# A change to a kernel

A Trainium2 kernel in Tile for eight cores. Each change is traced through the code before it is run; then its result is given, and at the end why.

## The inputs

From the reference program:

~~~python
D_MODEL = 1024
BATCH = 1
SEQ = 1024
DEPTH = 1
D_MIX = D_MODEL
D_CONV = D_MIX // 2
CONV_GROUPS = 8
D_GLA = D_MIX - D_CONV
GLA_HEADS = 4
HEAD_V = D_GLA // GLA_HEADS
HEAD_K = HEAD_V // 2
D_GLA_K = GLA_HEADS * HEAD_K
GATE_RANK = 16
GATE_NORMALIZER = 16.0
CHUNK = 64
D_FF = 2816
CONV_WIDTH = 3
EPS = 1e-6
SPLIT_SIZES = (D_CONV, D_CONV, D_CONV,
               D_GLA_K, D_GLA_K, D_GLA, D_GLA,
               GATE_RANK, GATE_RANK)
D_IN = sum(SPLIT_SIZES)
kernel_name = "hybrid_shortconv_gla_convffn_encoder"
_drawn_inputs = setup_float32
def setup_float32(seed: int = 0) -> dict:
    key = jax.random.key(0)
    ks = jax.random.split(key, 20)
    f32 = jnp.float32
    nrm = lambda k, shape, scale: jax.random.normal(k, shape, f32) * scale
    gain = lambda k, shape: 1.0 + 0.05 * jax.random.normal(k, shape, f32)
    return {
        "x": jax.random.normal(ks[0], (BATCH, SEQ, D_MODEL), f32),
        "norm_mix_pre": gain(ks[1], (DEPTH, D_MODEL)),
        "norm_mix_post": gain(ks[2], (DEPTH, D_MODEL)),
        "norm_ffn_pre": gain(ks[3], (DEPTH, D_MODEL)),
        "norm_ffn_post": gain(ks[4], (DEPTH, D_MODEL)),
        "w_in": nrm(ks[5], (DEPTH, D_MODEL, D_IN), D_MODEL ** -0.5),
        "conv_a": nrm(ks[6], (DEPTH, CONV_WIDTH, D_CONV), CONV_WIDTH ** -0.5),
        "gate_up_fwd": nrm(ks[7], (DEPTH, GATE_RANK, D_GLA_K), GATE_RANK ** -0.5),
        "gate_bias_fwd": nrm(ks[8], (DEPTH, D_GLA_K), 0.1),
        "gate_up_bwd": nrm(ks[9], (DEPTH, GATE_RANK, D_GLA_K), GATE_RANK ** -0.5),
        "gate_bias_bwd": nrm(ks[10], (DEPTH, D_GLA_K), 0.1),
        "gla_head_norm": gain(ks[11], (DEPTH, HEAD_V)),
        "w_out": nrm(ks[12], (DEPTH, D_MIX, D_MODEL), D_MIX ** -0.5),
        "w_up": nrm(ks[13], (DEPTH, D_MODEL, 2 * D_FF), D_MODEL ** -0.5),
        "conv_ffn": nrm(ks[14], (DEPTH, CONV_WIDTH, 2 * D_FF), CONV_WIDTH ** -0.5),
        "w_down": nrm(ks[15], (DEPTH, D_FF, D_MODEL), D_FF ** -0.5),
    }
def setup_float32(seed=0):
    import zlib
    import numpy as np
    out = dict(_drawn_inputs(seed))
    spreads = {}
    factors = {'gate_bias_fwd': 4.621, 'gate_bias_bwd': 4.306}
    for name, (base, spread) in spreads.items():
        noise = np.random.default_rng([zlib.crc32(name.encode()), seed]).standard_normal(out[name].shape)
        drawn = base * np.exp(spread * noise) if base else spread * noise
        out[name] = jnp.asarray(drawn.astype(out[name].dtype))
    for name, factor in factors.items():
        out[name] = (out[name] * factor).astype(out[name].dtype)
    return out
def setup_inputs():
    return {k: jnp.asarray(v).astype(jnp.bfloat16) for k, v in setup_float32(0).items()}
~~~

## The kernel

This version passes the check below.

~~~python
import math
import concourse.bass as bass
from concourse import mybir
from concourse.libnrt import (
    TRN2_NUM_CORES_PER_NODE,
    PhysicalAddress,
    get_dma_mask_from_physical,
    logical_to_physical_core_id,
)
from concourse.kernels.custom_comms.operand import DstId, remote_transfer
BF = mybir.dt.bfloat16
F32 = mybir.dt.float32
ACT = mybir.ActivationFunctionType
OP = mybir.AluOpType
ET = mybir.EngineType
P = 128
T = 1024
D = 1024
KT = 8
DFF = 2816
HF = DFF // 2
NF = HF // P
EPS = 1e-6
OWN = 130
OWX = 132
def input_shard_spec():
    return {
        "gate_up_fwd": (None, None, ("core_a", "core_b")),
        "gate_up_bwd": (None, None, ("core_a", "core_b")),
        "gate_bias_fwd": (None, ("core_a", "core_b")),
        "gate_bias_bwd": (None, ("core_a", "core_b")),
    }
class Peers:
    def __init__(self, arm):
        self.r = arm.logical % 8
        self.base = arm.logical - self.r
        self.par = arm.node_id_4 & 1
        self.me = arm.pa.phys
    def phys(self, r):
        return logical_to_physical_core_id(self.base + r, self.par, trn_type="TRN2")
    def mask(self, r):
        return get_dma_mask_from_physical(self.me, self.phys(r))
    def mask_from(self, a, b):
        return get_dma_mask_from_physical(self.phys(a), self.phys(b))
    def send(self, r, mask, sem, src, dst):
        pa = PhysicalAddress.from_phys(self.phys(r))
        return remote_transfer(
            dst_ids=[DstId(rid=pa.rid, pnc=pa.pnc)],
            dma_engine_mask=mask,
            remote_sem=sem.sem,
            src=src,
            dst=dst,
        )
    def spread(self, n=2):
        taken, masks = 0, {}
        order = sorted(range(8), key=lambda d: bin(self.mask(d)).count("1"))
        for d in order:
            free = self.mask(d) & ~taken
            mine = [e for e in range(16) if free >> e & 1][:n]
            assert len(mine) == n
            masks[d] = sum(1 << e for e in mine)
            taken |= masks[d]
        return masks
def kernel(tc, ins, outs):
    nc = tc.nc
    x = ins["x"][0]
    w_in = ins["w_in"][0]
    w_out = ins["w_out"][0]
    w_up = ins["w_up"][0]
    w_down = ins["w_down"][0]
    out = outs[0][0]
    groups = [list(range(8))]
    pid = nc.partition_id()
    head = pid // 2
    u = pid % 2
    import contextlib
    with contextlib.ExitStack() as st:
        st.enter_context(nc.allow_low_precision("bf16 operands"))
        st.enter_context(nc.allow_non_contiguous_dma("weight column slices"))
        const = st.enter_context(tc.sbuf_pool(name="const", bufs=1))
        wts = st.enter_context(tc.sbuf_pool(name="wts", bufs=1))
        act = st.enter_context(tc.sbuf_pool(name="act", bufs=1))
        work = st.enter_context(tc.sbuf_pool(name="work", bufs=2))
        psum = st.enter_context(tc.psum_pool(name="ps", bufs=8))
        def ps(shape, dt=F32):
            return psum.tile(shape, dt, tag="ps", name="ps")
        mst = contextlib.ExitStack()
        mix = mst.enter_context(tc.sbuf_pool(name="mix", bufs=1))
        def after(inst, other):
            tc.add_manual_dep(
                inst.ins, other.ins.name,
                mybir.DependencyInfo(mybir.DependencyClass.Sync, mybir.DependencyReason.DATA),
                reason="bounded prefetch",
            )
        xts = []
        for i in range(8):
            if i == 4:
                xw = act.tile([P, D], BF, name="xw")
                nc.sync.dma_start(out=xw[:], in_=x[bass.ds(pid * P, P), :])
            xt = mix.tile([P, D], BF, tag="xt", bufs=8, name="xt")
            nc.sync.dma_start(out=xt[:], in_=x[i * P:(i + 1) * P, :])
            xts.append(xt)
        prowA = const.tile([10, P], BF, name="prowA")
        wr = mix.tile([P, KT, 224], BF, tag="wr", name="wr")
        w_in_k = w_in.rearrange("(k p) c -> p k c", p=P)
        nc.scalar.dma_start(out=prowA[0:8, :], in_=ins["norm_mix_pre"][0].rearrange("(k p) -> k p", p=P))
        nc.scalar.dma_start(out=wr[:, :, 0:64], in_=w_in_k[:, :, bass.ds(pid * 64 + 2048, 64)])
        nc.scalar.dma_start(out=wr[:, :, 64:96], in_=w_in_k[:, :, 3072:3104])
        nc.scalar.dma_start(out=wr[:, :, 96:160], in_=w_in_k[:, :, bass.ds(head * 64 + 1536, 64)])
        nc.scalar.dma_start(out=wr[:, :, 160:224], in_=w_in_k[:, :, bass.ds(head * 64 + 1792, 64)])
        nc.scalar.preload_act_table_set("natural_log_exp_and_others")
        warm = mix.tile([P, D], BF, tag="junk", bufs=1, name="junk")
        nc.vector.memset(warm[:], 0.0)
        wps = ps([P, 512])
        for _ in range(10):
            nc.tensor.matmul(wps[:], warm[:, 0:P], warm[:, 0:512], start=True, stop=True)
        ident = const.tile([P, P], BF, name="ident")
        nc.gpsimd.memset(ident[:], 1.0)
        nc.gpsimd.affine_select(
            out=ident[:], in_=ident[:], pattern=[[1, P]], compare_op=OP.is_equal,
            fill=0.0, base=0, channel_multiplier=-1,
        )
        prow = const.tile([96, P], BF, name="prow")
        gup = const.tile([32, P], BF, name="gup")
        nc.gpsimd.memset(gup[:], 0.0)
        gp = nc.gpsimd
        gp.dma_start(out=prowA[8:9, 0:64], in_=ins["gate_bias_fwd"][0:1, :])
        gp.dma_start(out=prowA[8:9, 64:128], in_=ins["gate_bias_bwd"][0:1, :])
        gp.dma_start(out=gup[0:16, 0:64], in_=ins["gate_up_fwd"][0])
        gp.dma_start(out=gup[16:32, 64:128], in_=ins["gate_up_bwd"][0])
        gp.dma_start(out=prowA[9:10, :], in_=ins["gla_head_norm"][0:1, :])
        w2 = wts.tile([P, KT, 2048], BF, tag="wbig", name="w2")
        for c0, s0 in ((0, 512), (512, 1024), (1024, 0), (1536, 2560)):
            for hh in range(2):
                nc.sync.dma_start(
                    out=w2[:, :, c0 + 256 * hh:c0 + 256 * hh + 256],
                    in_=w_in_k[:, :, s0 + 256 * hh:s0 + 256 * hh + 256],
                )
        cf = ins["conv_ffn"][0]
        nc.sync.dma_start(out=prow[66:78, :], in_=ins["conv_a"][0].rearrange("t (k p) -> (t k) p", p=P))
        nc.sync.dma_start(out=prow[78:86, :], in_=ins["norm_mix_post"][0].rearrange("(k p) -> k p", p=P))
        nc.sync.dma_start(out=prow[86:94, :], in_=ins["norm_ffn_pre"][0].rearrange("(k p) -> k p", p=P))
        for t in range(3):
            nc.sync.dma_start(out=prow[11 * t:11 + 11 * t, :], in_=cf[t, bass.ds(u * HF, HF)].rearrange("(k p) -> k p", p=P))
            nc.sync.dma_start(out=prow[33 + 11 * t:44 + 11 * t, :], in_=cf[t, bass.ds(u * HF + DFF, HF)].rearrange("(k p) -> k p", p=P))
        gpost = const.tile([P, D], BF, name="gpost")
        nc.sync.dma_start(out=gpost[:], in_=ins["norm_ffn_post"][0:1, :].broadcast_to([P, D]))
        wo = wts.tile([P, KT, D], BF, tag="wmid", name="wo")
        wo_v = w_out.rearrange("(k p) c -> p k c", p=P)
        pieces = []
        for k2 in range(8):
            pieces.append(nc.sync.dma_start(out=wo[:, k2:k2 + 1, :], in_=wo_v[:, k2:k2 + 1, :]))
        wug = wts.tile([P, KT, HF], BF, name="wug")
        wuv = wts.tile([P, KT, HF], BF, name="wuv")
        w_up_k = w_up.rearrange("(k p) c -> p k c", p=P)
        def bounded(inst, n=3):
            after(inst, pieces[-n])
            pieces.append(inst)
        held = []
        for c0 in range(0, HF, 256):
            n = min(256, HF - c0)
            for wt, o0 in ((wug, 0), (wuv, DFF)):
                d_ = nc.sync.dma_start(out=wt[:, :, c0:c0 + n], in_=w_up_k[:, :, bass.ds(u * HF + (o0 + c0), n)])
                bounded(d_)
                if len(pieces) == 15:
                    held.append(d_)
        ones_d = const.tile([P, P], BF, name="ones_d")
        nc.vector.memset(ones_d[:], 1.0 / D)
        ones_e = const.tile([P, P], BF, name="ones_e")
        nc.vector.memset(ones_e[:], 1.0 / P)
        sgn = const.tile([P, 2], F32, name="sgn")
        nc.vector.memset(sgn[0:64, 0:1], 1.0 / 16)
        nc.vector.memset(sgn[64:128, 0:1], -1.0 / 16)
        nc.vector.memset(sgn[0:64, 1:2], -1.0 / 16)
        nc.vector.memset(sgn[64:128, 1:2], 1.0 / 16)
        epsc = const.tile([P, 1], F32, name="epsc")
        nc.vector.memset(epsc[:], EPS)
        mhalf = const.tile([P, 1], F32, name="mhalf")
        nc.vector.memset(mhalf[:], -0.5)
        lnq = const.tile([P, 1], F32, name="lnq")
        nc.vector.memset(lnq[:], math.log(0.125))
        g_pre_t = const.tile([P, 8], F32, name="g_pre_t")
        g_pre = g_pre_t[:]
        pB = const.tile([P, 2], F32, name="pB")
        bias = pB[:, 0:1]
        hnorm = pB[:, 1:2]
        def gpre():
            ptp = ps([P, 8], BF)
            nc.tensor.transpose(ptp[:], prowA[0:8, :], ident[0:8, 0:8])
            nc.vector.tensor_copy(g_pre_t[:], ptp[:])
        def biases():
            ptb = ps([P, 10], BF)
            nc.tensor.transpose(ptb[:], prowA[:], ident[0:10, 0:10])
            nc.vector.tensor_copy(pB[:], ptb[:, 8:10])
        def rsqrt1(dst, src):
            nc.gpsimd.tensor_scalar(dst, src, EPS, 0.0, OP.add, OP.add)
            nc.gpsimd.tensor_tensor(dst, dst, mhalf[:], OP.pow)
        def rsqrt(dst, src, eps, tmp=None):
            t_ = dst if tmp is None else tmp
            nc.scalar.activation(t_, src, ACT.Ln, bias=epsc[:] if eps else 0.0)
            nc.scalar.activation(dst, t_, ACT.Exp, scale=-0.5)
        o_got = act.tile([P, 4, OWN], BF, name="o_got")
        h2 = act.tile([P, KT, OWN], BF, name="h2")
        g_got = act.tile([P, NF, P], BF, name="g_got")
        cst = st.enter_context(contextlib.ExitStack())
        cc = cst.enter_context(
            tc.collective(replica_groups=groups, shared_outs=[o_got[:], h2[:], g_got[:]], sems=3)
        )
        s_o, s_h, s_g = cc.sems
        def arms():
            return tc.SwitchCoreId([ET.Pool], n=TRN2_NUM_CORES_PER_NODE)
        wa = wts.tile([P, KT, 352], BF, name="wa")
        def wv():
            nc.vector.tensor_tensor(
                wa[:, :, 0:96], wr[:, :, 0:96], g_pre.unsqueeze(2).broadcast_to([P, KT, 96]), OP.mult)
        def wqk():
            for a in range(2):
                nc.gpsimd.tensor_tensor(
                    wa[:, :, 96 + 128 * a:224 + 128 * a].rearrange("p k (d f) -> p k d f", d=2),
                    wr[:, :, 96 + 64 * a:160 + 64 * a].unsqueeze(2).broadcast_to([P, KT, 2, 64]),
                    g_pre.unsqueeze(2).unsqueeze(3).broadcast_to([P, KT, 2, 64]), OP.mult)
        xT = act.tile([P, KT, T + 4], BF, tag="xT", name="xT")
        nc.vector.memset(xT[:, :, 0:2], 0.0)
        nc.vector.memset(xT[:, :, T + 2:T + 4], 0.0)
        ms = const.tile([P, 9], F32, name="ms")
        rs = const.tile([P, 9], F32, name="rs")
        vtok = mix.tile([P, 8, 64], BF, name="vtok")
        lrT = mix.tile([32, T + 1], BF, name="lrT")
        nc.vector.memset(lrT[:, 0:1], 0.0)
        X = mix.tile([P, T], F32, name="X")
        Xc = X[:].rearrange("p (c t) -> p c t", t=P)
        q_in = mix.tile([P, T], BF, name="q_in")
        k_in = mix.tile([P, T], BF, name="k_in")
        ktok = mix.tile([P, 8, P], BF, name="ktok")
        lnx = const.tile([P, 9], F32, name="lnx")
        qk = [None] * 4
        lrps = [None] * 2
        vls = [None] * 8
        lrts = [None] * 8
        def stats(i, eng=nc.scalar):
            src = xts[i] if i < 8 else xw
            vec = eng is nc.vector
            junk = mix.tile([P, D], BF, tag="junkv" if vec else "junk", bufs=1, name="junk")
            if vec:
                nc.vector.scalar_tensor_tensor(junk[:], src[:], 1.0 / D, src[:], OP.mult, OP.mult, accum_out=ms[:, i:i + 1])
            else:
                nc.scalar.activation(junk[:], src[:], ACT.Square, scale=1.0 / 32, accum_out=ms[:, i:i + 1])
        def roots(i, n=1):
            rsqrt(rs[:, i:i + n], ms[:, i:i + n], EPS, tmp=lnx[:, i:i + n])
        def transp(i):
            xt = xts[i]
            tp = ps([P, KT, P], BF)
            for k in range(KT):
                nc.tensor.transpose(tp[:, k, :], xt[:, k * P:(k + 1) * P], ident[:])
            nc.vector.tensor_copy(xT[:, :, 2 + i * P:2 + (i + 1) * P], tp[:])
        def vlm(i):
            vl = ps([P, 96])
            for k in range(KT):
                nc.tensor.matmul(vl[:], xT[:, k, 2 + i * P:2 + (i + 1) * P], wa[:, k, 0:96], start=k == 0, stop=k == KT - 1)
            vls[i] = vl
        def lrt_(i):
            lrt = mix.tile([P, 32], BF, tag="lrt", bufs=3, name="lrt")
            nc.scalar.activation(lrt[:], vls[i][:, 64:96], ACT.Copy, scale=rs[:, i:i + 1])
            lrts[i] = lrt
        def vt(i):
            nc.vector.tensor_scalar(vtok[:, i, :], vls[i][:, 0:64], rs[:, i:i + 1], rs[:, i:i + 1], OP.mult, OP.mult)
        def lrm(i):
            hf = i // 4
            if i % 4 == 0:
                lrps[hf] = ps([32, 512], BF)
            nc.tensor.transpose(lrps[hf][:, (i % 4) * P:(i % 4 + 1) * P], lrts[i][:], ident[:])
            if i % 4 == 3:
                nc.scalar.copy(lrT[:, 1 + hf * 512:1 + (hf + 1) * 512], lrps[hf][:])
        def qkm(hf, a, k0, k1):
            if k0 == 0:
                qk[2 * hf + a] = ps([P, 512])
            for k in range(k0, k1):
                nc.tensor.matmul(
                    qk[2 * hf + a][:], wa[:, k, 96 + 128 * a:224 + 128 * a],
                    xT[:, k, 2 + hf * 512:2 + (hf + 1) * 512], start=k == 0, stop=k == KT - 1)
        pres = [None] * 2
        eqk = [None] * 2
        def prem(hf):
            pre = ps([P, 512])
            nc.tensor.matmul(pre[0:64, :], gup[:, 0:64], lrT[:, 1 + hf * 512:513 + hf * 512], start=True, stop=True)
            nc.tensor.matmul(pre[64:128, :], gup[:, 64:128], lrT[:, hf * 512:512 + hf * 512], start=True, stop=True)
            pres[hf] = pre
        abs_, mns = [None] * 2, [None] * 2
        def gate_act(hf):
            ab = mix.tile([P, 512], F32, tag="ab", bufs=2, name="ab")
            nc.scalar.activation(ab[:], pres[hf][:], ACT.Abs, bias=bias)
            nc.scalar.activation(ab[:], ab[:], ACT.Exp, scale=-1.0)
            nc.scalar.activation(ab[:], ab[:], ACT.Ln, bias=1.0)
            abs_[hf] = ab
        def gate_min(hf):
            mn = mix.tile([P, 512], F32, tag="mn", bufs=2, name="mn")
            nc.vector.tensor_scalar(mn[:], pres[hf][:], bias, 0.0, OP.add, OP.min)
            mns[hf] = mn
        def gate_scan(hf):
            sl = slice(hf * 512, (hf + 1) * 512)
            mn = mns[hf]
            nc.vector.tensor_tensor_scan(
                X[:, sl], mn[:], abs_[hf][:], 0.0 if hf == 0 else X[:, 511:512], OP.add, OP.subtract)
            dd = mn[:].rearrange("p (c t) -> p c t", t=P)
            nc.vector.tensor_tensor(
                dd, Xc[:, 4 * hf:4 * hf + 4, :],
                Xc[:, 4 * hf:4 * hf + 4, 64:65].broadcast_to([P, 4, P]), OP.subtract,
            )
        def gate_exp(hf):
            eq = mix.tile([P, 512], BF, tag="ee", bufs=3, name="eq")
            ek = mix.tile([P, 512], BF, tag="ee", bufs=3, name="ek")
            nc.scalar.activation(ek[:], mns[hf][:], ACT.Exp, scale=sgn[:, 1:2])
            nc.scalar.activation(eq[:], mns[hf][:], ACT.Exp, scale=sgn[:, 0:1], bias=lnq[:])
            eqk[hf] = (eq, ek)
        def kscaled(hf):
            sl = slice(hf * 512, (hf + 1) * 512)
            eq, ek = eqk[hf]
            nc.vector.tensor_tensor(k_in[:, sl], qk[2 * hf + 1][:], ek[:], OP.mult)
        def qscaled(hf):
            sl = slice(hf * 512, (hf + 1) * 512)
            eq, ek = eqk[hf]
            nc.vector.tensor_tensor(q_in[:, sl], qk[2 * hf][:], eq[:], OP.mult)
        def ktm(hf):
            kt = ps([P, 4, P], BF)
            for c in range(4):
                nc.tensor.transpose(kt[:, c, :], k_in[:, (4 * hf + c) * P:(4 * hf + c + 1) * P], ident[:])
            nc.scalar.copy(ktok[:, 4 * hf:4 * hf + 4, :], kt[:])
        am = mix.tile([P, 2, 8, P], BF, tag="wr", name="am")
        scs = {}
        def scm(hf, d):
            sc = ps([P, 4, P])
            for c in range(4):
                cs = slice((4 * hf + c) * P, (4 * hf + c + 1) * P)
                nc.tensor.matmul(sc[:, c, :], k_in[64 * d:64 * d + 64, cs], q_in[64 * d:64 * d + 64, cs], start=True, stop=True)
            scs[hf, d] = sc
        def amc(hf, d):
            dst = am[:, d, 4 * hf:4 * hf + 4, :]
            if d == 0:
                nc.scalar.copy(dst, scs[hf, d][:])
            else:
                nc.vector.tensor_copy(dst, scs[hf, d][:])
            sg = 1 if d == 0 else -1
            nc.gpsimd.affine_select(
                out=dst, in_=dst, pattern=[[0, 4], [sg, P]], compare_op=OP.is_ge,
                fill=0.0, base=0, channel_multiplier=-sg,
            )
        hO = act.tile([P, KT, OWX], BF, name="hO")
        xo = act.tile([P, KT, OWX], BF, name="xo")
        xwn = mix.tile([P, D], BF, tag="xt", bufs=8, name="xt")
        def own_scale():
            nc.vector.tensor_scalar(xwn[:], xw[:], rs[:, 8:9], 0.0, OP.mult, OP.add)
        def own_T():
            tp = ps([P, KT, P], BF)
            for k in range(KT):
                nc.tensor.transpose(tp[:, k, :], xwn[:, k * P:(k + 1) * P], ident[:])
            return tp
        def own_evac(tp):
            nc.vector.tensor_tensor(
                hO[:, :, 2:130], tp[:], g_pre.unsqueeze(2).broadcast_to([P, KT, P]), OP.mult)
        xh = const.tile([P, KT, 2, 2], BF, name="xh")
        sqh = const.tile([P, KT, 4], BF, name="sqh")
        Rh = const.tile([P, 4], F32, name="Rh")
        def halo():
            nc.gpsimd.tensor_copy(xh[:, :, 0, :], xT[:, :, bass.ds(pid * P, 2)])
            nc.gpsimd.tensor_copy(xh[:, :, 1, :], xT[:, :, bass.ds(pid * P + 130, 2)])
            xf = xh[:].rearrange("p k a b -> p k (a b)")
            nc.gpsimd.tensor_tensor(sqh[:], xf, xf, OP.mult)
            nc.gpsimd.tensor_tensor(xf, xf, g_pre.unsqueeze(2).broadcast_to([P, KT, 4]), OP.mult)
        def halo_root():
            mh = ps([P, 4])
            for k in range(KT):
                nc.tensor.matmul(mh[:], ones_d[:], sqh[:, k, :], start=k == 0, stop=k == KT - 1)
            rsqrt(Rh[:], mh[:], EPS)
        def halo_fin():
            nc.gpsimd.tensor_tensor(hO[:, :, 0:2], xh[:, :, 0, :], Rh[:, 0:2].unsqueeze(1).broadcast_to([P, KT, 2]), OP.mult)
            nc.gpsimd.tensor_tensor(hO[:, :, 130:132], xh[:, :, 1, :], Rh[:, 2:4].unsqueeze(1).broadcast_to([P, KT, 2]), OP.mult)
        arg = const.tile([P, 2, 8], F32, name="arg")
        fac = const.tile([P, 2, 8], F32, name="fac")
        dec = const.tile([P, 8], F32, name="dec")
        kvs = mix.tile([P, 8, 64], F32, tag="ab", bufs=2, name="ab")
        sp = mix.tile([P, 8, 64], BF, name="sp")
        osb = mix.tile([P, 8, OWN], BF, tag="junkv", bufs=1, name="junk")[0:64, :, :]
        def args():
            nc.gpsimd.tensor_tensor(arg[0:64, 0, 1:8], Xc[0:64, 1:8, 64], Xc[0:64, 0:7, 127], OP.subtract)
            nc.gpsimd.tensor_tensor(arg[64:128, 0, 0:7], Xc[64:128, 0:7, 64], Xc[64:128, 1:8, 0], OP.subtract)
            nc.gpsimd.tensor_tensor(arg[0:64, 1, :], Xc[0:64, :, 127], Xc[0:64, :, 64], OP.subtract)
            nc.gpsimd.tensor_tensor(arg[64:128, 1, ::-1], Xc[64:128, :, 0], Xc[64:128, :, 64], OP.subtract)
        def facs():
            nc.scalar.activation(fac[:], arg[:], ACT.Exp, scale=sgn[:, 0:1])
        def decs():
            nc.gpsimd.tensor_tensor(dec[0:64, :], fac[0:64, 0, :], fac[0:64, 1, :], OP.mult)
            nc.gpsimd.tensor_tensor(dec[64:128, :], fac[64:128, 0, ::-1], fac[64:128, 1, :], OP.mult)
        kvh = []
        def kvm(hf):
            if hf == 0:
                kvh.append(ps([P, 8, 64]))
            kv = kvh[0]
            for c in range(4 * hf, 4 * hf + 4):
                nc.tensor.matmul(kv[0:64, c, :], ktok[:, c, 0:64], vtok[:, c, :], start=True, stop=True)
                nc.tensor.matmul(kv[64:128, 7 - c, :], ktok[:, c, 64:128], vtok[:, c, :], start=True, stop=True)
        def states(fill):
            kv = kvh[0]
            nc.vector.tensor_tensor(kvs[:], kv[:], fac[:, 1, :].unsqueeze(2).broadcast_to([P, 8, 64]), OP.mult)
            for n in range(1, 7):
                nc.vector.scalar_tensor_tensor(kvs[:, n, :], kvs[:, n - 1, :], dec[:, n:n + 1], kvs[:, n, :], OP.mult, OP.add)
                if n < 5:
                    spc(n - 1)
                fill(2)
            nc.vector.tensor_tensor(
                sp[0:64, 5:8, :], kvs[0:64, 4:7, :], fac[0:64, 0, 5:8].unsqueeze(2).broadcast_to([64, 3, 64]), OP.mult)
            nc.vector.tensor_tensor(
                sp[64:128, 0:3, :], kvs[64:128, 6:3:-1, :], fac[64:128, 0, 0:3].unsqueeze(2).broadcast_to([64, 3, 64]), OP.mult)
        def spc(n):
            nc.scalar.mul(sp[0:64, n + 1, :], kvs[0:64, n, :], fac[0:64, 0, n + 1:n + 2])
            nc.scalar.mul(sp[64:128, 6 - n, :], kvs[64:128, n, :], fac[64:128, 0, 6 - n:7 - n])
        ops_ = [None] * 2
        def om(hf):
            op = ps([64, 4, P])
            for c in range(4):
                cc_ = 4 * hf + c
                nc.tensor.matmul(op[:, c, :], vtok[:, cc_, :], am[:, 0, cc_, :], start=c == 0, stop=False, skip_group_check=True)
                nc.tensor.matmul(op[:, c, :], vtok[:, cc_, :], am[:, 1, cc_, :], start=False, stop=False, skip_group_check=True)
            ops_[hf] = op
        def oi(hf):
            op = ops_[hf]
            for c in range(4):
                cc_ = 4 * hf + c
                cs = slice(cc_ * P, (cc_ + 1) * P)
                nc.tensor.matmul(op[:, c, :], sp[:, cc_, :], q_in[:, cs], start=False, stop=True, skip_group_check=True)
        def oc(hf):
            op = ops_[hf]
            if hf == 0:
                nc.scalar.copy(osb[0:64, 0:4, 1:129], op[:])
                nc.vector.tensor_copy(osb[0:64, 1:5, 0], op[:, :, 127])
                nc.vector.tensor_copy(osb[0:64, 0:3, 129], op[:, 1:4, 0])
            else:
                nc.vector.tensor_copy(osb[0:64, 4:8, 1:129], op[:])
                nc.scalar.copy(osb[0:64, 5:8, 0], op[:, 0:3, 127])
                nc.scalar.copy(osb[0:64, 3:7, 129], op[:, :, 0])
        yT = act.tile([P, KT, OWN], BF, name="yT")
        cv = act.tile([P, 4, 3, OWX], BF, name="cv")
        mcv = act.tile([P, 4, OWX], F32, name="mcv")
        ya = act.tile([P, 4, OWN], F32, name="ya")
        sgo = act.tile([P, 4, OWN], BF, name="sgo")
        pT = const.tile([P, 94], F32, name="pT")
        pgs = [None] * 2
        egs = [None] * 2
        def params():
            ptp2 = ps([P, 94], BF)
            nc.tensor.transpose(ptp2[:], prow[0:94, :], ident[0:94, 0:94])
            nc.vector.tensor_copy(pT[:], ptp2[:])
        def convm(j):
            pj = ps([P, 3, OWX])
            for a in range(3):
                c0 = 512 * a + j * P
                for k in range(KT):
                    nc.tensor.matmul(pj[:, a, :], w2[:, k, c0:c0 + P], hO[:, k, :], start=k == 0, stop=k == KT - 1)
            nc.scalar.copy(cv[:, j, :, :], pj[:])
            nc.gpsimd.tensor_tensor(mcv[:, j, :], cv[:, j, 0, :], cv[:, j, 1, :], OP.mult)
        def convd(j):
            w = [pT[:, 66 + 4 * t + j:67 + 4 * t + j] for t in range(3)]
            nc.vector.tensor_scalar(ya[:, j, :], mcv[:, j, 1:131], w[1], 0.0, OP.mult, OP.add)
            nc.vector.scalar_tensor_tensor(ya[:, j, :], mcv[:, j, 0:130], w[0], ya[:, j, :], OP.mult, OP.add)
            nc.vector.scalar_tensor_tensor(ya[:, j, :], mcv[:, j, 2:132], w[2], ya[:, j, :], OP.mult, OP.add)
        def convf():
            nc.vector.tensor_tensor(yT[:, 0:4, :], ya[:], cv[:, :, 2, 1:131], OP.mult)
        def gom(j2):
            pg = ps([P, 2, OWN])
            for jj in range(2):
                c0 = 1536 + (2 * j2 + jj) * P
                for k in range(KT):
                    nc.tensor.matmul(pg[:, jj, :], w2[:, k, c0:c0 + P], hO[:, k, 1:131], start=k == 0, stop=k == KT - 1)
            pgs[j2] = pg
        def goa(j2):
            eg = work.tile([P, 2, OWN], F32, tag="eg", bufs=2, name="eg")
            nc.scalar.activation(eg[:], pgs[j2][:], ACT.Abs)
            nc.scalar.activation(eg[:], eg[:], ACT.Exp, scale=-1.0)
            nc.scalar.activation(eg[:], eg[:], ACT.Ln, bias=1.0)
            egs[j2] = eg
        def gob(j2):
            eg, pg = egs[j2], pgs[j2]
            nc.vector.scalar_tensor_tensor(eg[:], pg[:], 0.0, eg[:], OP.min, OP.subtract)
            nc.scalar.activation(eg[:], eg[:], ACT.Exp)
            nc.vector.scalar_tensor_tensor(sgo[:, 2 * j2:2 * j2 + 2, :], eg[:], hnorm, pg[:], OP.mult, OP.mult)
        def warmup(n):
            wt_ = ps([P, 512])
            for _ in range(n):
                nc.tensor.matmul(wt_[:], ident[:], wa[:].rearrange("p k c -> p (k c)")[:, 0:512], start=True, stop=True)
        V, A = nc.vector, nc.scalar
        with tc.manual_schedule(engines={ET.PE, ET.Activation, ET.DVE, ET.Pool}):
            transp(0)
            gpre()
            wv()
            stats(0)
            transp(1)
            stats(1, V)
            stats(2)
            vlm(0)
            transp(2)
            wqk()
            vlm(1)
            roots(0, 2)
            lrt_(0)
            lrt_(1)
            transp(3)
            stats(4)
            vt(0)
            vt(1)
            stats(3, V)
            vlm(2)
            lrm(0)
            transp(4)
            vlm(3)
            lrm(1)
            roots(2, 2)
            lrt_(2)
            lrt_(3)
            stats(6)
            transp(5)
            vt(2)
            vt(3)
            vlm(4)
            lrm(2)
            lrm(3)
            stats(5, V)
            transp(6)
            roots(4, 2)
            vlm(5)
            lrt_(4)
            stats(7)
            transp(7)
            lrt_(5)
            vt(4)
            vlm(6)
            vt(5)
            vlm(7)
            roots(6, 2)
            qkm(0, 1, 0, 4)
            lrm(4)
            lrm(5)
            lrt_(6)
            lrt_(7)
            qkm(0, 1, 4, 8)
            stats(8)
            roots(8, 1)
            lrm(6)
            lrm(7)
            vt(6)
            vt(7)
            nc.gpsimd.memset(arg[:], 0.0)
            nc.gpsimd.memset(sp[:], 0.0)
            nc.gpsimd.memset(osb[0:64, 0, 0:1], 0.0)
            nc.gpsimd.memset(osb[0:64, 7, OWN - 1:OWN], 0.0)
            halo()
            biases()
            prem(0)
            gate_act(0)
            gate_min(0)
            prem(1)
            gate_act(1)
            own_scale()
            otp = own_T()
            halo_root()
            halo_fin()
            gate_scan(0)
            gate_min(1)
            qkm(0, 0, 0, 8)
            gate_exp(0)
            gate_scan(1)
            args()
            nc.gpsimd.tensor_copy(xo[:], xT[:, :, bass.ds(pid * P, OWX)])
            sq = mix.tile([P, KT, OWX], BF, tag="junk", bufs=1, name="junk")
            qkm(1, 1, 0, 8)
            kscaled(0)
            qscaled(0)
            gate_exp(1)
            facs()
            decs()
            qkm(1, 0, 0, 8)
            ktm(0)
            scm(0, 0)
            scm(0, 1)
            amc(0, 0)
            kscaled(1)
            amc(0, 1)
            qscaled(1)
            own_evac(otp)
            nc.gpsimd.tensor_tensor(sq[:], xo[:], xo[:], OP.mult)
            kvm(0)
            ktm(1)
            scm(1, 0)
            scm(1, 1)
            kvm(1)
            amc(1, 0)
            amc(1, 1)
            convm(0)
            params()
            g_post, g_ffn = pT[:, 78:86], pT[:, 86:94]
            ones_x = const.tile([P, KT, P], BF, name="ones_x")
            ones_z = const.tile([P, KT, P], BF, name="ones_z")
            ms0 = const.tile([P, OWN], F32, name="ms0")
            emr = const.tile([P, OWN], BF, name="emr")
            gpf = const.tile([P, KT], F32, name="gpf")
            xog = act.tile([P, KT, OWN], BF, name="xog")
            side = []
            for m in range(KT):
                side.append((ones_x[:, m, :], ones_d[:], g_post[:, m:m + 1], 2.0))
                side.append((ones_z[:, m, :], ones_d[:], g_post[:, m:m + 1], g_post[:, m:m + 1]))
            def fill(n):
                for _ in range(min(n, len(side))):
                    dst, src, a, b = side.pop(0)
                    nc.vector.tensor_scalar(dst, src, a, b, OP.mult, OP.mult)
            states(fill)
            nc.gpsimd.tensor_tensor(gpf[:], g_post, g_ffn, OP.mult)
            convm(1)
            om(0)
            om(1)
            convd(0)
            msp = ps([P, OWX])
            for k in range(KT):
                nc.tensor.matmul(msp[:], ones_d[:], sq[:, k, :], start=k == 0, stop=k == KT - 1)
            nc.scalar.copy(ms0[:], msp[:, 1:131])
            nc.gpsimd.tensor_scalar(emr[:], ms0[:], EPS, EPS, OP.add, OP.mult)
            gom(0)
            goa(0)
            oi(0)
            oi(1)
            oc(0)
            oc(1)
            for arm in arms():
                pe = Peers(arm)
                masks = pe.spread()
                hh, uu = pe.r // 2, pe.r % 2
                cc.remote_dma_fused([
                    pe.send(d, masks[d], s_o, osb[0:64, d, :], o_got[64 * uu:64 * uu + 64, hh, :]) for d in range(8)
                ])
            gom(1)
            convd(1)
            gob(0)
            goa(1)
            convm(2)
            gob(1)
            convm(3)
            convd(2)
            for dst, src, a, b in side:
                nc.gpsimd.tensor_scalar(dst, src, a, b, OP.mult, OP.mult)
            side.clear()
            for m in range(KT):
                nc.gpsimd.tensor_scalar(xog[:, m, :], xo[:, m, 1:131], g_ffn[:, m:m + 1], 0.0, OP.mult, OP.add)
            cc.wait_inc(s_o, 16, acquire=[o_got[:]])
            osq = act.tile([P, 4, OWN], BF, name="osq")
            og = act.tile([P, 4, OWN], BF, name="og")
            rh = act.tile([P, 4, OWN], BF, name="rh")
            osq_i = nc.vector.tensor_tensor(osq[:], o_got[:], o_got[:], OP.mult)
            after(held[0], osq_i)
            convd(3)
            convf()
            nc.vector.tensor_tensor(og[:], o_got[:], sgo[:], OP.mult)
            lts = []
            for j2 in range(2):
                pm = ps([P, 2, OWN])
                for jj in range(2):
                    nc.tensor.matmul(pm[:, jj, :], ones_e[:], osq[:, 2 * j2 + jj, :], start=True, stop=False)
                    nc.tensor.matmul(pm[:, jj, :], ones_e[:], emr[:], start=False, stop=True)
                lt = work.tile([P, 2, OWN], F32, tag="lt", name="lt")
                rsqrt(rh[:, 2 * j2:2 * j2 + 2, :], pm[:], 0.0, tmp=lt[:])
                nc.vector.tensor_tensor(
                    yT[:, 4 + 2 * j2:6 + 2 * j2, :], og[:, 2 * j2:2 * j2 + 2, :], rh[:, 2 * j2:2 * j2 + 2, :], OP.mult)
            zps = []
            grp = ((0, 3), (3, 3), (6, 2))
            for g0, gn in grp:
                zp = ps([P, 3, OWN])
                for m in range(gn):
                    for k in range(4):
                        nc.tensor.matmul(zp[:, m, :], wo[:, k, (g0 + m) * P:(g0 + m + 1) * P], yT[:, k, :], start=m == 0 and k == 0, stop=False, skip_group_check=True)
                zps.append(zp)
        mst.close()
        ffn = st.enter_context(tc.sbuf_pool(name="ffn", bufs=1, reuse_waits="tile"))
        zg = ffn.tile([P, KT, OWN], BF, name="zg")
        zf = ffn.tile([P, KT, OWN], BF, name="zf")
        zq = ffn.tile([P, KT, OWN], BF, name="zq")
        xz = ffn.tile([P, KT, OWN], BF, name="xz")
        with tc.manual_schedule(engines={ET.PE, ET.Activation, ET.DVE, ET.Pool}):
            def zfe(i):
                g0, gn = grp[i]
                gs = slice(g0, g0 + gn)
                nc.vector.tensor_tensor(zf[:, gs, :], zps[i][:, 0:gn, :], gpf[:, gs].unsqueeze(2).broadcast_to([P, gn, OWN]), OP.mult)
            for (g0, gn), zp in zip(grp, zps):
                for m in range(gn):
                    for k in range(4, KT):
                        nc.tensor.matmul(zp[:, m, :], wo[:, k, (g0 + m) * P:(g0 + m + 1) * P], yT[:, k, :], start=False, stop=k == KT - 1, skip_group_check=True)
                gs = slice(g0, g0 + gn)
                nc.scalar.activation(zq[:, gs, :], zp[:, 0:gn, :], ACT.Square)
                nc.vector.tensor_tensor(xz[:, gs, :], zp[:, 0:gn, :], xo[:, gs, 1:131], OP.mult)
                if g0 == 0:
                    zfe(0)
            zfe(1)
            zfe(2)
            s1, s2, s3 = ps([P, OWN]), ps([P, OWN]), ps([P, OWN])
            for g0, gn in grp:
                for m in range(g0, g0 + gn):
                    nc.tensor.matmul(s1[:], ones_d[:], zq[:, m, :], start=m == 0, stop=m == KT - 1)
                for m in range(g0, g0 + gn):
                    nc.tensor.matmul(s3[:], ones_z[:, m, :], zq[:, m, :], start=m == 0, stop=m == KT - 1)
                for m in range(g0, g0 + gn):
                    nc.tensor.matmul(s2[:], ones_x[:, m, :], xz[:, m, :], start=m == 0, stop=m == KT - 1)
            rz = const.tile([P, OWN], F32, name="rz")
            lnz = const.tile([P, OWN], F32, name="lnz")
            rzb = const.tile([P, OWN], BF, name="rzb")
            rsqrt(rz[:], s1[:], EPS, tmp=lnz[:])
            nc.scalar.activation(rzb[:], lnz[:], ACT.Exp, scale=-0.5)
            s0 = const.tile([P, OWN], F32, name="s0")
            def zstep(eng, a, b, add):
                if add:
                    eng.tensor_tensor(zf[:, a:b, :], zf[:, a:b, :], xog[:, a:b, :], OP.add)
                else:
                    eng.tensor_tensor(zf[:, a:b, :], zf[:, a:b, :], rzb[:].unsqueeze(1).broadcast_to([P, b - a, OWN]), OP.mult)
            nc.vector.tensor_tensor(s0[:], s3[:], rz[:], OP.mult)
            zstep(nc.gpsimd, 6, 8, False)
            zstep(nc.gpsimd, 6, 8, True)
            zstep(nc.vector, 0, 3, False)
            nc.vector.tensor_tensor(s0[:], s0[:], s2[:], OP.add)
            zstep(nc.vector, 3, 6, False)
            nc.vector.tensor_tensor(s0[:], s0[:], rz[:], OP.mult)
            zstep(nc.vector, 0, 3, True)
            nc.vector.tensor_tensor(s0[:], s0[:], ms0[:], OP.add)
            rx = const.tile([P, OWN], BF, name="rx")
            lnr = const.tile([P, OWN], F32, name="lnr")
            rsqrt(rx[:], s0[:], EPS, tmp=lnr[:])
            warmup(6)
            zstep(nc.vector, 3, 6, True)
            h2o = ffn.tile([P, KT, OWN], BF, name="h2o")
            for a in range(2):
                ks = slice(4 * a, 4 * a + 4)
                nc.vector.tensor_tensor(h2o[:, ks, :], zf[:, ks, :], rx[:].unsqueeze(1).broadcast_to([P, 4, OWN]), OP.mult)
            for g0, gn in grp:
                zp = zps[g0 // 3]
                for m in range(gn):
                    zg_last = nc.scalar.mul(zg[:, g0 + m, :], zp[:, m, :], g_post[:, g0 + m:g0 + m + 1])
            nc.scalar.preload_act_table_set("silu_and_others")
        x2 = ffn.tile([P, KT, P], BF, name="x2")
        for arm in arms():
            pe = Peers(arm)
            cc.remote_dma_fused([pe.send(pe.r ^ 1, pe.mask(pe.r ^ 1), s_h, h2o[:], h2[:])])
        cc.wait_inc(s_h, 16, acquire=[h2[:]])
        wda = wts.tile([P, 16, D], BF, tag="wbig", name="wda")
        wdb = wts.tile([P, 6, D], BF, tag="wmid", name="wdb")
        def wd(k):
            return wda[:, k, :] if k < 16 else wdb[:, k - 16, :]
        for k in range(2 * NF):
            first = u * HF + k * P if k < NF else HF - u * HF + (k - NF) * P
            d_ = nc.sync.dma_start(out=wd(k), in_=w_down[bass.ds(first, P), :])
            bounded(d_, 4)
            if k == 0:
                after(d_, zg_last)
        g_own = ffn.tile([P, NF, P], BF, name="g_own")
        g_oth = ffn.tile([P, NF, P], BF, name="g_oth")
        ups = {}
        def up_own(i, half):
            wt = (wug, wuv)[half]
            up = ps([P, 2, OWN])
            for k in range(KT):
                nc.tensor.matmul(up[:, 0, :], wt[:, k, i * P:(i + 1) * P], h2o[:, k, :], start=k == 0, stop=k == KT - 1, skip_group_check=True)
            ups[i, half] = up
        def up_peer(i, half):
            wt = (wug, wuv)[half]
            up = ups[i, half]
            for k in range(KT):
                nc.tensor.matmul(up[:, 1, :], wt[:, k, i * P:(i + 1) * P], h2[:, k, :], start=k == 0, stop=k == KT - 1, skip_group_check=True)
        for i in range(3):
            for half in range(2):
                up_own(i, half)
        for i in range(NF):
            us = []
            for half in range(2):
                if i >= 3:
                    up_own(i, half)
                up_peer(i, half)
                up = ups[i, half]
                b0 = 33 * half + i
                w = [pT[:, b0 + 11 * t:b0 + 11 * t + 1] for t in range(3)]
                cu = ffn.tile([P, 2, P], F32, tag="cu%d" % half, bufs=2, name="cu")
                nc.scalar.activation(cu[:], up[:, :, 1:129], ACT.Copy, scale=w[1])
                nc.vector.scalar_tensor_tensor(cu[:], up[:, :, 0:128], w[0], cu[:], OP.mult, OP.add)
                nc.vector.scalar_tensor_tensor(cu[:], up[:, :, 2:130], w[2], cu[:], OP.mult, OP.add)
                us.append(cu)
            sg_ = ffn.tile([P, 2, P], F32, tag="sg", bufs=2, name="sg")
            silu_last = nc.scalar.activation(sg_[:], us[0][:], ACT.Silu)
            pool_ = nc.vector if i == NF - 1 else nc.gpsimd
            g_last = pool_.tensor_tensor(g_oth[:, i, :], sg_[:, 1, :], us[1][:, 1, :], OP.mult)
            pool_.tensor_tensor(g_own[:, i, :], sg_[:, 0, :], us[1][:, 0, :], OP.mult)
            if i == 0:
                g_first = g_last
            if i in (3, 7, 10):
                a = {3: 0, 7: 4, 10: 8}[i]
                for arm in arms():
                    pe = Peers(arm)
                    cc.remote_dma_fused([
                        pe.send(pe.r ^ 1, pe.mask(pe.r ^ 1), s_g, g_oth[:, a:i + 1, :], g_got[:, a:i + 1, :])
                    ])
        cc.wait_inc(s_g, 48, acquire=[g_got[:]])
        x2t = ffn.tile([P, D], BF, name="x2t")
        x2_i = nc.gpsimd.tensor_tensor(x2[:], zg[:, :, 1:129], rzb[:, 1:129].unsqueeze(1).broadcast_to([P, KT, P]), OP.mult)
        after(x2_i, g_first)
        xp = ps([P, D], BF)
        for m in range(KT):
            nc.tensor.transpose(xp[:, m * P:(m + 1) * P], x2[:, m, :], ident[:])
        nc.vector.tensor_tensor(x2t[:], xp[:], xw[:], OP.add)
        cst.close()
        all_a = ffn.tile([P, 3, D], BF, name="all_a")
        all_b = ffn.tile([P, 4, D], BF, name="all_b")
        for t_ in (all_a, all_b):
            after(nc.gpsimd.memset(t_[:].rearrange("p a b -> p (a b)").bitcast(F32), 0.0), g_first)
        cc = cst.enter_context(tc.collective(replica_groups=groups, shared_outs=[all_a[:], all_b[:]], sems=2))
        s_f, s_f2 = cc.sems
        with tc.issue_after(silu_last.ins):
            nc.scalar.preload_act_table_set("natural_log_exp_and_others")
        y2 = [ps([P, 512]) for _ in range(2)]
        m2 = const.tile([P, 4], F32, name="m2")
        r2 = const.tile([P, 2], F32, name="r2")
        yg = ffn.tile([P, D], BF, name="yg")
        fin = ffn.tile([P, D], BF, name="fin")
        for k0 in (0, NF):
            for hf in range(2):
                for k in range(k0, k0 + NF):
                    src = g_own[:, k, :] if k < NF else g_got[:, k - NF, :]
                    nc.tensor.matmul(y2[hf][:], src, wd(k)[:, hf * 512:(hf + 1) * 512], start=k == 0, stop=k == 2 * NF - 1)
        for i in range(2):
            junk = ffn.tile([P, 512], F32, tag="junk2", bufs=2, name="junk2")
            nc.scalar.activation(junk[:], y2[i][:], ACT.Square, scale=1.0 / 32, accum_out=m2[:, i:i + 1])
        nc.vector.tensor_tensor(yg[:, 0:512], y2[0][:], gpost[:, 0:512], OP.mult)
        nc.vector.tensor_tensor(m2[:, 3:4], m2[:, 0:1], m2[:, 1:2], OP.add)
        rsqrt(r2[:, 0:1], m2[:, 3:4], EPS, tmp=r2[:, 1:2])
        nc.vector.tensor_tensor(yg[:, 512:1024], y2[1][:], gpost[:, 512:1024], OP.mult)
        nc.scalar.mul(yg[:, 512:1024], yg[:, 512:1024], r2[:, 0:1])
        nc.vector.tensor_scalar(yg[:, 0:512], yg[:, 0:512], r2[:, 0:1], 0.0, OP.mult, OP.add)
        for hf in range(2):
            sl = slice(hf * 512, (hf + 1) * 512)
            nc.vector.tensor_tensor(fin[:, sl], yg[:, sl], x2t[:, sl], OP.add)
        for arm in arms():
            pe = Peers(arm)
            if pe.r != 0:
                cc.remote_dma_fused([
                    pe.send(0, pe.mask(0), s_f if pe.r < 4 else s_f2, fin[:],
                            all_a[:, pe.r - 1, :] if pe.r < 4 else all_b[:, pe.r - 4, :])
                ])
            else:
                cc.wait_entry_barrier(synchronizes=[])
        for q, sem in ((0, s_f), (1, s_f2)):
            for arm in arms():
                pe = Peers(arm)
                if pe.r == 0:
                    n = sum(bin(pe.mask_from(a, 0)).count("1") for a in range(max(1, 4 * q), 4 * q + 4))
                    cc.wait_inc(sem, n, acquire=[(all_a, all_b)[q][:]])
        ov = out.rearrange("(r p) f -> p r f", p=P)
        nc.sync.dma_start(out=ov[:, 0, :], in_=fin[:])
        nc.sync.dma_start(out=ov[:, 1:4, :], in_=all_a[:])
        nc.sync.dma_start(out=ov[:, 4:8, :], in_=all_b[:])
~~~

## The check

Each version is built for the chip and then run in the instruction-level simulator with its race detector on. The run must end, and the outputs must be finite and agree with the reference within bounds. A version can fail by a data race, a semaphore race, a deadlock, NaN or inf, wrong values, a read of memory that it has not written, or a refusal by the build. The simulator fills memory that was never written with NaN and refuses most reads of bytes that still belong to an earlier tile. Tile gives a tile its slot at its first write; tiles of one tag take their slots in the order in which the code first writes them, while other ready work may be reordered; a deadlock over slots is found when the kernel is built. The race detector takes semaphore waits and drains, with what follows from them, as order. Queue order serves between TensorE's matmuls and transposes, except in the row-tile case below; on another engine it does not order a compute instruction's write after an earlier compute instruction's read, whatever the distance. It also counts as data races, when nothing orders them, two engines on one PSUM bank and 32-partition quadrant, reads included; two matmuls from different row tiles of one tiling mode into one bank and quadrant; and two Pool instructions in which different Q7 cores both read or both write the same 16 partitions, the cores being counted from each operand's start partition. A wait on an engine's compute instruction covers its earlier compute instructions. Most reads of SBUF or PSUM bytes last written under another tensor's name are refused, padding included.

## Change 1, to the kernel above

~~~diff
--- before.py
+++ after.py
@@ -162,7 +162,7 @@
             for wt, o0 in ((wug, 0), (wuv, DFF)):
                 d_ = nc.sync.dma_start(out=wt[:, :, c0:c0 + n], in_=w_up_k[:, :, bass.ds(u * HF + (o0 + c0), n)])
                 bounded(d_)
-                if len(pieces) == 15:
+                if len(pieces) == 14:
                     held.append(d_)
         ones_d = const.tile([P, P], BF, name="ones_d")
         nc.vector.memset(ones_d[:], 1.0 / D)
@@ -240,7 +240,7 @@
         def stats(i, eng=nc.scalar):
             src = xts[i] if i < 8 else xw
             vec = eng is nc.vector
-            junk = mix.tile([P, D], BF, tag="junkv" if vec else "junk", bufs=1, name="junk")
+            junk = mix.tile([P, D], BF, tag="junkv" if vec and i < 8 else "junk", bufs=1, name="junk")
             if vec:
                 nc.vector.scalar_tensor_tensor(junk[:], src[:], 1.0 / D, src[:], OP.mult, OP.mult, accum_out=ms[:, i:i + 1])
             else:
@@ -526,6 +526,8 @@
             transp(6)
             roots(4, 2)
             vlm(5)
+            biases()
+            prem(0)
             lrt_(4)
             stats(7)
             transp(7)
@@ -541,30 +543,28 @@
             lrt_(6)
             lrt_(7)
             qkm(0, 1, 4, 8)
-            stats(8)
-            roots(8, 1)
             lrm(6)
             lrm(7)
             vt(6)
             vt(7)
+            gate_act(0)
+            gate_min(0)
             nc.gpsimd.memset(arg[:], 0.0)
             nc.gpsimd.memset(sp[:], 0.0)
             nc.gpsimd.memset(osb[0:64, 0, 0:1], 0.0)
             nc.gpsimd.memset(osb[0:64, 7, OWN - 1:OWN], 0.0)
             halo()
-            biases()
-            prem(0)
-            gate_act(0)
-            gate_min(0)
             prem(1)
             gate_act(1)
-            own_scale()
-            otp = own_T()
+            stats(8, V)
+            roots(8)
+            qkm(0, 0, 0, 8)
             halo_root()
             halo_fin()
             gate_scan(0)
             gate_min(1)
-            qkm(0, 0, 0, 8)
+            own_scale()
+            otp = own_T()
             gate_exp(0)
             gate_scan(1)
             args()
~~~

### Trace

1. The diff, hunk by hunk.
 - `held` picks the piece at `len(pieces) == 14` instead of 15 (sync queue weight DMAs).
 - `stats` on VectorE with i = 8 takes tag "junk" instead of "junkv".
 - `biases()` and `prem(0)` move up to just after `vlm(5)` (a bank for `ptb`, one for `pre`).
 - `stats(8)` moves to VectorE after `gate_act(1)`, followed by `roots(8)`. `gate_act(0)`, `gate_min(0)` move ahead of the Pool memsets. `qkm(0, 0, 0, 8)` moves ahead of `halo_root()`. `own_scale()` and `own_T()` move after `gate_min(1)`.

2. Held piece. `pieces` has 8 entries from `wo`; c0 runs 0, 256, ..., 1280, two DMAs each, so lengths go 9 to 20. Length 14 is the `wuv` piece at c0 = 512; length 15 was `wug` at c0 = 768. Exactly one piece matches, so `held[0]` exists. `after(held[0], osq_i)` makes that DMA wait for `osq_i`. Can `osq_i` need anything behind it on the sync queue? It needs `o_got`, hence `oi`, `osb`, q/k/v and `xT`; `x`, `w2`, `prow`, `gpost` and `wo` are all issued earlier. The `wug` and `wuv` pieces behind it are read only by `up_own` and `up_peer`, and the `w_down` loads by the `y2` matmuls, all after the exchange. No cycle forms.

3. Early `prem(0)`. It reads `lrT[:, 1:513]` and `lrT[:, 0:512]`. Column 0 comes from the memset; columns 1 to 512 from the copy in `lrm(3)`, where i % 4 == 3 and hf = 0. `lrm(3)` stands before `stats(5, V)`, hence before `vlm(5)`. The later copy in `lrm(7)` writes 513 to 1024, disjoint. `gup` has its memset and two DMAs before. All bytes read are written.

4. Early `biases()`. It transposes `prowA[:]`, ten rows: 0-7 from the scalar DMA, 8 in two halves, 9 from `gla_head_norm`. All precede in the code. `pB` is written by the VectorE copy before `gate_act(0)` and `gate_min(0)` read `bias`.

5. PSUM slots, 8 of tag "ps". Does the long life of `pre0` exhaust them? Tiles whose release lies later in the code:
 - at `pre0`: vl4, vl5, pre0 = 3 (`ptb` is released by its copy);
 - at tp7: vl4, vl5, pre0, tp7 = 4;
 - at vl7: pre0, vl6, vl7, with vl4 and vl5 released by `vt(4)`, `vt(5)`;
 - at `lrps[1]`: pre0, vl6, vl7, qk1, lrps1 = 5;
 - at pre1: qk1, pre1 = 2, since `gate_act(0)` and `gate_min(0)` now stand before it;
 - at qk0: qk1, pre1, qk0 = 3; at `mh`: 4; at `otp`: qk1, qk0, otp = 3;
 - at the scores: otp, qk3, qk2, sc00, sc01 = 5, the same set as before.
 The peak stays under 8, so no PE write waits on a release behind itself.

6. Tag "junkv", bufs=1. `osb` lives here and is first written by its memset, now before `stats(8, V)`. Would the statistics tile queue behind `osb`, which lives until the send? The expression `vec and i < 8` is False at i = 8, so it takes "junk". The last "junkv" user before `osb` is `stats(5, V)`, earlier in the code.

7. Tag "junk", bufs=1. Order of first writes: warm, ACT statistics, `stats(7)`, now `stats(8, V)`, then `sq`. `sq` is written after `own_evac`, so the VectorE tile is released by then. The VectorE write waits for ACT's `stats(7)`, which depends on nothing later. The slot keeps the size of `sq`, 2112 B.

8. Value of `ms[:, 8]`. The ACT form squares x/32, giving x²/1024 summed; the VectorE form sums x·(1/D)·x with D = 1024. Equal, with an fp32 accumulator. `roots(8)` defaults to n=1 and fills `rs[:, 8:9]` before `own_scale()`. The Trainium skill's VectorE page warns that a same-engine [P,1] statistic used by the very next VectorE op reads stale without a semaphore; here ACT sits between producer and `own_scale`, and both crossings carry Tile's waits. Both SBUF inputs are `xw` from partition 0, so the different-quadrant hazard is absent.

9. Moved own tile. `xwn` is the ninth "xt" tile; the eight `xts` have their last readers in `transp(0..7)` and `stats(0..7)`, all earlier. `own_T` follows `own_scale`, and `own_evac(otp)` still comes later.

10. Bank sharing. `pre0` is read by ACT's Abs and VectorE's min in one bank; the Trainium skill's PSUM page counts even two readers as a collision. Both readers are tracked accesses of one tile, so they are serialised. `prem` writes two column halves from row tile 0 only. Pool's own sequence (memsets, `halo`, `halo_fin`, `args`) is unchanged.

11. Weighing. Every moved read has its writer earlier in the code, and the slot counts stay below their limits. The riskiest new access is the VectorE statistics write after `osb` takes "junkv"; it closes on `"junkv" if vec and i < 8 else "junk"`. The forecast is a pass.

Verdict before the run: it passes the check (chance of passing: 92 in 100).

### Result

The version passed the check.

## Why change 1 passed

A near version deadlocked:

~~~text
concourse.bass_interp.DeadlockException: Deadlock detected!
Tile junk_524 (needed by I-525, InstTensorScalarPtr from kernel.py::245) is waiting for a slot of tag 'junkv' of pool 'mix' (bufs=1); all of that tag's slots are held by junk_261.
If the tiles on a line above must be live at the same time, raise bufs= for their tag or give some of them another tag.
Core 0, ins I-205, InstDMACopy from kernel.py::163 deadlocked waiting for instruction I-1056, InstTensorTensor from kernel.py::654 to complete in instruction I-205
Core 0, ins I-206, InstDMACopy from kernel.py::163 deadlocked waiting for instruction I-205, InstDMACopy from kernel.py::163 to start in instruction I-206
[cut]
~~~

From that version to this one:

~~~diff
--- before.py
+++ after.py
@@ -241,5 +241,5 @@
             src = xts[i] if i < 8 else xw
             vec = eng is nc.vector
-            junk = mix.tile([P, D], BF, tag="junkv" if vec else "junk", bufs=1, name="junk")
+            junk = mix.tile([P, D], BF, tag="junkv" if vec and i < 8 else "junk", bufs=1, name="junk")
             if vec:
                 nc.vector.scalar_tensor_tensor(junk[:], src[:], 1.0 / D, src[:], OP.mult, OP.mult, accum_out=ms[:, i:i + 1])
~~~

The weak place is the one-slot tag "junkv". `osb` is also a "junkv" tile, first written by `nc.gpsimd.memset(osb[0:64, 0, 0:1], 0.0)`. The change moves the ninth statistics tile behind that memset and onto VectorE. `osb` keeps the slot until the `s_o` sends have read it.

Those sends need `oc`, hence `gate_scan`, `kscaled` and `states`. All of these have VectorE work behind `stats(8, V)` in an order held by `tc.manual_schedule`. A "junkv" request at i = 8 would therefore wait for its own successors. The line `tag="junkv" if vec and i < 8 else "junk"` prevents it. On "junk" the preceding user is ACT's `stats(7)`, which needs nothing later, and `sq` is first written only afterwards.

The near version lacks `and i < 8`. Its message says `junk_524`, needed by the `InstTensorScalarPtr`, waits for tag 'junkv' held by `junk_261`; that holder is most likely `osb`, which is named "junk". I-205, a weight DMA, waits for I-1056, the `InstTensorTensor` that is likely `osq_i`. That is a consequence through `after(held[0], osq_i)`, and I-206 is stuck behind I-205. The deciding rule, first-write order and slots held until release, comes from the stated check and is confirmed by the message.

The moved `prem(0)` is also sound: `lrm(3)` and `biases()` precede its readers, and at most five PSUM slots are live there.

On a chip. No chip run of this version is shown, and a pass in the simulator leaves that open.

The trace in hindsight. The forecast was right. Step 6 decided it: it asked whether the statistics tile would queue behind `osb` and closed the doubt on the tag expression that the near version lacks. Step 7 completed it by checking the order on "junk". The recounts hold: piece 14 is the `wuv` DMA at c0 = 512, the lengths run 9 to 20, five PSUM slots are live at `lrps[1]`, and `sq` takes 8 × 132 × 2 = 2112 bytes. The pass settles in the simulator the doubts on the new held piece, the early `prem(0)` and the later own tile.

To carry over. When a scratch write is moved past the first write of a long-lived tile in the same one-slot tag, check whether that tile's last reader depends on work queued behind the scratch write under a manual schedule.
